# A change to a kernel

A Trainium2 kernel in Tile for eight cores. Each change is traced through the code before it is run; then its result is given, and at the end why.

## The inputs

From the reference program:

~~~python
D_MODEL = 1024
BATCH = 1
SEQ = 512
DEPTH = 2
N_MIXERS = 2
MEM_LEN = 256
EPS = 1e-6
A_HEADS = 12
A_KV_HEADS = 2
A_HEAD_DIM = 64
WINDOW = 128
BLOCK = 128
N_BUCKETS = 32
MAX_DISTANCE = 128
B_QK_HEADS = 3
B_V_HEADS = 6
B_HEAD_DIM = 128
B_CONV = 4
CHUNK = 64
X_HEADS = 4
X_HEAD_DIM = 64
D_FF = 2816
FFN_CONV = 3
A_Q = A_HEADS * A_HEAD_DIM
A_KV = A_KV_HEADS * A_HEAD_DIM
X_Q = X_HEADS * X_HEAD_DIM
B_QK = B_QK_HEADS * B_HEAD_DIM
B_V = B_V_HEADS * B_HEAD_DIM
B_QKV = 2 * B_QK + B_V
IN_A = A_Q + 2 * A_KV + X_Q
IN_B = B_QKV + B_V + 2 * B_V_HEADS + X_Q
MIX_WIDTH = A_Q + X_Q
N_A_LAYERS = (DEPTH + 1) // 2
N_B_LAYERS = DEPTH // 2
kernel_name = "hybrid_swa_sink_deltanet_memxattn_convglu"
_drawn_inputs = setup_float32
def setup_float32(seed: int = 0) -> dict:
    key = jax.random.key(0)
    ks = jax.random.split(key, 24)
    f32 = jnp.float32
    def dense(k, shape, fan_in):
        return jax.random.normal(k, shape, f32) * (fan_in ** -0.5)
    def gain(k, shape):
        return 1.0 + 0.02 * jax.random.normal(k, shape, f32)
    dt = jnp.exp(jax.random.uniform(ks[13], (N_B_LAYERS, B_V_HEADS), f32,
                                    math.log(1e-3), math.log(1e-1)))
    return {
        'x': jax.random.normal(ks[0], (BATCH, SEQ, D_MODEL), f32),
        'mem': jax.random.normal(ks[1], (BATCH, MEM_LEN, D_MODEL), f32),
        'rel_bias': 0.5 * jax.random.normal(ks[2], (N_BUCKETS, A_HEADS), f32),
        'norm_mix_g': gain(ks[3], (DEPTH, D_MODEL)),
        'norm_mem_g': gain(ks[4], (DEPTH, D_MODEL)),
        'w_mem_kv': dense(ks[5], (DEPTH, D_MODEL, 2 * X_Q), D_MODEL),
        'w_out': dense(ks[6], (DEPTH, MIX_WIDTH, D_MODEL), MIX_WIDTH),
        'w_in_a': dense(ks[7], (N_A_LAYERS, D_MODEL, IN_A), D_MODEL),
        'sinks_a': 0.5 * jax.random.normal(ks[8], (N_A_LAYERS, A_HEADS), f32),
        'w_in_b': dense(ks[9], (N_B_LAYERS, D_MODEL, IN_B), D_MODEL),
        'conv_qkv_b': dense(ks[10], (N_B_LAYERS, B_CONV, B_QKV), B_CONV),
        'a_log_b': jnp.log(jax.random.uniform(ks[11], (N_B_LAYERS, B_V_HEADS), f32, 1.0, 16.0)),
        'dt_bias_b': dt + jnp.log(-jnp.expm1(-dt)),
        'out_norm_g_b': gain(ks[12], (N_B_LAYERS, B_HEAD_DIM)),
        'norm_ffn_g': gain(ks[14], (DEPTH, D_MODEL)),
        'w_gate_up': dense(ks[15], (DEPTH, D_MODEL, 2 * D_FF), D_MODEL),
        'ffn_conv_w': dense(ks[16], (DEPTH, FFN_CONV, D_FF), FFN_CONV),
        'ffn_conv_b': 0.02 * jax.random.normal(ks[17], (DEPTH, D_FF), f32),
        'w_down': dense(ks[18], (DEPTH, D_FF, D_MODEL), D_FF),
        'final_norm_g': gain(ks[19], (D_MODEL,)),
    }
def setup_float32(seed=0):
    import zlib
    import numpy as np
    out = dict(_drawn_inputs(seed))
    spreads = {}
    factors = {'norm_mix_g': 3.614,
     'norm_mem_g': 8.0,
     'sinks_a': 8.0,
     'out_norm_g_b': 23.719,
     'ffn_conv_b': 11.119,
     'final_norm_g': 8.057,
     'norm_ffn_g': 7.537}
    for name, (base, spread) in spreads.items():
        noise = np.random.default_rng([zlib.crc32(name.encode()), seed]).standard_normal(out[name].shape)
        drawn = base * np.exp(spread * noise) if base else spread * noise
        out[name] = jnp.asarray(drawn.astype(out[name].dtype))
    for name, factor in factors.items():
        out[name] = (out[name] * factor).astype(out[name].dtype)
    return out
def setup_inputs():
    return {k: jnp.asarray(v).astype(jnp.bfloat16) for k, v in setup_float32(0).items()}
~~~

## The kernel

This version passes the check below. Parts that the changes do not touch are left out, as marked.

~~~python
import math
import ml_dtypes
import numpy as np
from concourse import bass, mybir
from concourse.kernels.custom_comms import mesh
BF = mybir.dt.bfloat16
F32 = mybir.dt.float32
ACT = mybir.ActivationFunctionType
ALU = mybir.AluOpType
ENG = mybir.EngineType
AXX = mybir.AxisListType.X
GROUPS = [list(range(8))]
# ... lines 13 to 28 left out
def _consts():
    i = np.arange(128)
    ident = np.eye(128)
# ... lines 32 to 53 left out
def _body(tc, ins, outs):
    nc = tc.nc
    V, S, P, T = nc.vector, nc.scalar, nc.gpsimd, nc.tensor
# ... lines 57 to 73 left out
    ):
        cur = [sb]
        def t_(shape, dt=BF, name=None, tag=None, pool=None):
            return (pool or cur[0]).tile(shape, dt, name=name, tag=tag or name)
        def ps(shape=(128, 512), dt=F32):
            full = pp.tile([128, 512 if dt == F32 else 1024], dt, name="ps", tag="ps")
            n = int(np.prod(shape[1:]))
            v = full[: shape[0], :n]
            if len(shape) == 3:
                v = v.rearrange("p (a b) -> p a b", a=shape[1])
            return v
# ... lines 85 to 87 left out
        ident, blk, ones = cb[:, 0:128], cb[:, 128:256], cb[:, 256:384]
# ... lines 89 to 91 left out
        def warm(n):
            for _ in range(n):
                T.matmul(wps[:], wz[:, 0:128], wz[:], start=True, stop=True)
        SP = nc.sync
# ... lines 96 to 110 left out
        S.dma_start(out=cb[:], in_=cb_d[:, :])
        S.dma_start(out=gv[0:16, :], in_=ins["norm_mix_g"][:, :].rearrange("l (k p) -> (l k) p", p=128))
        S.dma_start(out=gv[16:32, :], in_=ins["norm_mem_g"][:, :].rearrange("l (k p) -> (l k) p", p=128))
        P.dma_start(out=rb[0:32, :], in_=ins["rel_bias"][:, :])
        P.dma_start(out=oh[:], in_=oh_d[:, :])
        P.dma_start(out=gv[32:48, :], in_=ins["norm_ffn_g"][:, :].rearrange("l (k p) -> (l k) p", p=128))
        P.dma_start(out=gv[48:56, :], in_=ins["final_norm_g"][:].rearrange("(k p) -> k p", p=128))
        P.dma_start(out=sk[:], in_=ins["sinks_a"][0:1, :].to_broadcast([128, 12]))
        SP.dma_start(out=xo[:], in_=xin[0, bass.ds(pid * 64, 64), :])
        SP.dma_start(out=xh[0:64, :], in_=xin[0, bass.ds(((pid + 6) % 8) * 64, 64), :])
        SP.dma_start(out=xh[64:128, :], in_=xin[0, bass.ds(((pid + 7) % 8) * 64, 64), :])
        SP.dma_start(out=vm[:], in_=valid_d[bass.ds(pid, 1), :])
# ... lines 123 to 132 left out
        P.dma_start(out=cv[0:12, :], in_=fw[:, :, 0:256].rearrange("l j (c p) -> l j c p", p=128))
        P.dma_start(out=cv[12:18, 0:96], in_=fw[:, :, 256:352])
        P.dma_start(out=cv[18:22, :], in_=fb[:, 0:256].rearrange("l (c p) -> l c p", p=128))
        P.dma_start(out=cv[22:24, 0:96], in_=fb[:, 256:352])
        SP.dma_start(out=cv[24:28, :], in_=cq[0, :, bass.ds(hq_ * 128, 128)])
        SP.dma_start(out=cv[28:32, :], in_=cq[0, :, bass.ds(hq_ * 128 + 384, 128)])
        SP.dma_start(out=cv[32:36, :], in_=cq[0, :, bass.ds(h_ * 128 + 768, 128)])
        P.dma_start(out=cv[36:37, :], in_=ins["out_norm_g_b"][:, :])
        SP.dma_start(out=ab[:, 0:1], in_=ins["a_log_b"][0:1, bass.ds(h_, 1)].to_broadcast([128, 1]))
        SP.dma_start(out=ab[:, 1:2], in_=ins["dt_bias_b"][0:1, bass.ds(h_, 1)].to_broadcast([128, 1]))
# ... lines 143 to 156 left out
        def gcol(which, l, n):
            o = {"mix": 0, "mem": 16, "ffn": 32, "fin": 48}[which] + 8 * l
            return gT[:, o : o + 8].unsqueeze(2).to_broadcast([128, 8, n])
# ... lines 160 to 163 left out
        for q4 in range(2):
            p_k = ps((128, 4, 192), BF)
# ... lines 166 to 172 left out
        for h2 in range(2):
# ... lines 174 to 209 left out
        SP.dma_start(out=cb2[:], in_=cb2_d[:, :])
        SP.dma_start(out=cf[:], in_=cf_d[:, :])
# ... lines 212 to 215 left out
        eps = t_([128, 1], F32, name="eps", pool=sb)
        V.memset(eps[:], EPS)
        S.preload_act_table_set(EXPSET)
        def rstd_tok(x, n, nm, pool=None):
# ... lines 220 to 226 left out
        hT0 = t_([128, 8, 64], F32, name="hT0", tag="hA", pool=sb)
# ... lines 228 to 246 left out
        p_k = ps((128, 192))
# ... lines 248 to 260 left out
        for jt, n, rc in ((0, 128, rh), (1, 64, ro)):
# ... lines 262 to 269 left out
        def q_proj(p_q, c0, n):
            for c in range(c0, c0 + n):
                o = c * 128 if c < 6 else 1024 + (c - 6) * 128
                for k in range(8):
                    for u in range(2):
                        T.matmul(
                            p_q[:, c - c0, :], wa[:, k, o : o + 128], hl[:, k, u, 128:192], start=k + u == 0, stop=k + u == 8
                        )
        def q_evac(p_q, moves, n):
            for dp, ds0, sp_ in moves:
                V.tensor_tensor(
                    qbd[dp, ds0 : ds0 + n, dp], p_q[sp_, 0:n, :], rq[dp].unsqueeze(1).to_broadcast([64, n, 64]), ALU.mult
                )
        cT = t_([128, 37], F32, name="cT", pool=sb)
        c_ps = ps((128, 37), BF)
        T.transpose(c_ps, cv[:], ident[0:37, 0:37])
        V.tensor_copy(cT[:], c_ps)
        CS = (128, 128, 96)
# ... lines 288 to 290 left out
        for i in range(3):
            for j in range(4):
                r = 24 + i * 4 + j
                P.tensor_scalar(dq[:, i, j, :], ident, cT[:, r : r + 1], 0.5, ALU.mult, ALU.mult)
        mg1 = t_([128, 8, 1, 256], name="mg1", tag="ev20", pool=sb)
        for k in range(8):
            P.tensor_scalar(mg1[:, k, 0, :], memr[:, k, :], gT[:, 24 + k : 25 + k], None, ALU.mult)
# ... lines 298 to 303 left out
        for k in range(8):
            g = gT[:, 16 + k : 17 + k]
            V.tensor_scalar(mg0[:, k, 0, :], memr[:, k, :], g, None, ALU.mult)
            V.scalar_tensor_tensor(mg0[:, k, 1, :], memr[:, k, :], g, mg0[:, k, 0, :], ALU.mult, ALU.subtract)
        p_r = ps((128, 256))
        for i in range(2):
            T.matmul(p_r[:, i * 128 : i * 128 + 128], rm[i][:].to_broadcast([128, 128]), identf[:], start=True, stop=True)
        mrow = t_([128, 256], F32, name="mrow", pool=sb)
        V.tensor_copy(mrow[:], p_r)
        memK = [t_([128, 2, 256], F32 if l == 0 else BF, name=f"memK{l}", pool=sb) for l in range(2)]
        memV = [t_([128, 2, 256], name=f"memV{l}", pool=sb) for l in range(2)]
        def mem_k(l, mg):
# ... lines 316 to 321 left out
            V.tensor_tensor(memK[l][:], pk, mrow[:].unsqueeze(1).to_broadcast([128, 2, 256]), ALU.mult)
        def mem_v(l, mg):
            pv = ps((128, 2, 256))
            for i in range(2):
                for k in range(8):
# ... lines 327 to 349 stand in the diff
                n = min(3, npair - c0)
                for kt, w in ((0, 128), (1, width - 128)):
                    p_t = ps((128, n, 128), BF)
                    for c in range(n):
                        T.transpose(p_t[0:w, c, :], pr[:, c0 + c, kt * 128 : kt * 128 + w], ident)
                    (V.tensor_copy if kt == 0 else copy2)(pT[0:w, kt, c0 : c0 + n, :], p_t[0:w])
            return pT
        mix0 = t_([128, 8, 64], name="mix0", pool=sb)
        sc = []
        for i in range(3):
            p_ = ps((128, 2, 193))
            T.matmul(p_, blk, bt[:, 2 * i : 2 * i + 2, :], start=True, stop=False)
            T.matmul(p_, ones[0:1, :], vm[:].unsqueeze(1).to_broadcast([1, 2, 193]), start=False, stop=False)
            for j in range(2):
                T.matmul(p_[:, j, 0:192], qbd[:, 2 * i + j, :], kd[:], start=False, stop=j == 1)
            sc.append(p_)
        pr = softmax("sa", sc, 192, 1)
        q_proj(p_qx, 6, 2)
# ... lines 368 to 378 stand in the diff
                for kt in range(2):
                    T.matmul(po[:, c, :], memV[l][:, kt, c * 128 : c * 128 + 128], pT[:, kt, c, :], start=kt == 0, stop=kt == 1)
            V.tensor_copy(mix[0:64, 6:8, :], po[0:64, :, 0:64])
            copy2(mix[64:128, 6:8, :], po[64:128, :, 64:128])
        prx = cross_scores(0, qbd[:, 6:8, :])
        mem_v(0, mg0)
        for g0 in (0, 3):
# ... lines 386 to 389 left out
            V.tensor_copy(mix0[r, 0:3, :], po[0:64, :, 0:64])
            S.copy(mix0[r, 3:6, :], po[64:128, :, 64:128])
        def w_out_part(l, p_, mix, ks, first, last, fs=range(8)):
# ... lines 393 to 410 stand in the diff
                incs = [
                    cc.remote_dma_broadcast_einops(o, i, remote_sem=sem, **pat) for sem, (o, i, pat) in zip(cc.sems, parts)
                ]
# ... lines 414 to 449 stand in the diff
        P.memset(gs[:, :, 0:2], 0.0)
# ... lines 451 to 457 stand in the diff
            def proj(p_, c, u, ks):
                n = CS[c]
                for k in ks:
# ... lines 461 to 467 stand in the diff
                w = [cT[0:n, cw(l, j, c) : cw(l, j, c) + 1] for j in range(3)]
                V.tensor_scalar(u[0:n, :], gs[0:n, c, 2:514], w[2], None, ALU.mult)
                V.scalar_tensor_tensor(u[0:n, :], gs[0:n, c, 1:513], w[1], u[0:n, :], ALU.mult, ALU.add)
# ... lines 471 to 476 stand in the diff
                proj(p_, c, 1, range(8))
                V.tensor_tensor(act[0:n, c, :], p_, sg[0:n, c, :], ALU.mult)
            pg = [ps((CS[c], 512)) for c in range(3)]
# ... lines 480 to 484 left out
            if mid is not None:
                mid(g)
# ... lines 487 to 491 left out
            conv(2)
            up(1)
# ... lines 494 to 500 stand in the diff
                rc = t_([128, 8, (b - a) * 64], name=f"{nm}rc{i}", tag=f"rc{i}", pool=sb)
                parts.append((rc, ds_))
                pd = [ps((128, 8, 64)) for _ in range(a, b)]
                for cs in ((0, 1), (2,)):
                    for f in range(a, b):
                        for c in cs:
                            n = CS[c]
                            T.matmul(
                                pd[f - a], wd[l][0:n, c, f * 128 : f * 128 + 128], act[0:n, c, :], start=c == 0, stop=c == 2
# ... lines 510 to 524 stand in the diff
            src = ins["w_in_b"][0, :, :].rearrange("(k p) n -> p k n", p=128)
            after(
                SP.dma_start(out=wb[:, :, 640:652], in_=src[:, :, 2304:2316], allow_slow_non_contiguous=True),
                gate,
            )
            SP.dma_start(out=wb[:, :, 384:640], in_=src[:, :, 2316:2572])
# ... lines 531 to 548 stand in the diff
        P.memset(ep2[:], 128.0 * EPS * EPS)
        xbd = t_([128, 2, 128], name="xbd")
        P.memset(xbd[:], 0.0)
        p_ = ps((128, 2, 64))
        for c in range(2):
# ... lines 554 to 572 stand in the diff
        qT, kT, vT = qkv[:, 0, :], qkv[:, 1, :], qkv[:, 2, :]
        sqk = t_([128, 512], name="sqk")
        sqq = t_([128, 512], name="sqq")
        th = t_([128, 3, 512], F32, name="th")
        def projB(p_, i, ks):
            for k in ks:
                g = T.matmul(p_, wb[:, k, i * 128 : i * 128 + 128], rhs2[k], start=k == 0, stop=k == 7)
            return g
        def convB(p_, i, js, a=0, b=512):
            for j in js:
                T.matmul(p_, dq[:, i, j, :], qs[:, i, a + j : b + j], start=j == 0, stop=j == 3)
        def silu(i, p_, a=0, b=512):
            S.activation(th[:, i, a:b], p_, ACT.Tanh)
            V.scalar_tensor_tensor(qkv[:, i, a:b], th[:, i, a:b], 1.0, p_, ALU.add, ALU.mult)
        p_k, p_q = ps(), ps()
        g = projB(p_k, 1, range(8))
# ... lines 589 to 593 left out
        for e in range(2):
            r = slice(64 * e, 64 * e + 64)
            src = bar[:].rearrange("p (n e) i -> p e i n", e=2)[:, e]
            V.tensor_scalar(sp[r, 0, :], src[:, 0, :], -1.0, None, ALU.mult)
            V.tensor_scalar(sp[r, 1, :], src[:, 1, :], ab[0:64, 1:2], None, ALU.add)
        ea = t_([128, 1], F32, name="ea")
        S.activation(ea[:], ab[:, 0:1], ACT.Exp)
        S.activation(sa[:], sp[:], ACT.Abs)
        S.activation(sa[:], sa[:], ACT.Exp, scale=-1.0)
        S.activation(sa[:], sa[:], ACT.Ln, bias=1.0)
        S.preload_act_table_set(TANHSET)
        V.tensor_scalar(sp[:], sp[:], 0.0, None, ALU.max)
        V.tensor_tensor(sp[:], sp[:], sa[:], ALU.add)
        gg = t_([128, 4], F32, name="gg")
        V.tensor_scalar(gg[:], sp[:, 1, :], ea[:], -1.0, ALU.mult, ALU.mult)
        p_g = ps((128, 2, 4))
        T.matmul(p_g[:, 0, :], U, gg[:], start=True, stop=True)
# ... lines 611 to 625 stand in the diff
        for h in range(2):
            silu(1, p_ck[h], 256 * h, 256 * h + 256)
            r = slice(256 * h, 256 * h + 256)
            V.tensor_tensor(sqk[:, r], qkv[:, 1, r], qkv[:, 1, r], ALU.mult)
        DA = t_([128, 4, 128], name="DA")
        for n in range(4):
            T.matmul(p_ra[:, n, :], kwl[:, n : n + 1].to_broadcast([128, 128]), identf[:], start=False, stop=n == 3)
        for n in range(4):
            S.activation(DA[:, n, :], p_ra[:, n, :], ACT.Exp, bias=csn[:, n : n + 1])
        NT_ = 2
        AT = t_([128, 4, 128], name="AT")
        LT = [t_([128, 4, 128], name=f"LT{lv}") for lv in range(7)]
        Tt, Tn = [None] * NT_, [None] * NT_
        id2 = ident.unsqueeze(1).to_broadcast([128, 2, 128])
# ... lines 640 to 642 left out
        half = t_([128, 4], F32, name="half")
        P.memset(half[:], 0.5)
        def lt(lv, cs, eng):
            o = 256 + lv * 128
            eng.tensor_tensor(
                LT[lv][:, cs, :], AT[:, cs, :], cb2[:, o : o + 128].unsqueeze(1).to_broadcast([128, 2, 128]), ALU.mult
            )
        for h in range(NT_):
            cs = slice(2 * h, 2 * h + 2)
            p_kk = ps((128, 3, 128))
            for n in range(2):
                c = slice((2 * h + n) * 128, (2 * h + n) * 128 + 128)
                T.matmul(p_kk[:, n, :], kT[:, c], kT[:, c], start=True, stop=True)
            for n in range(2):
                c = slice((2 * h + n) * 128, (2 * h + n) * 128 + 128)
                T.matmul(p_kk[:, 2, n : n + 1], sqk[:, c], ones[:, 0:1], start=True, stop=True)
            V.tensor_scalar(sse[:, cs], p_kk[:, 2, 0:2], EPS, None, ALU.add)
            V.reciprocal(r2[:, cs], sse[:, cs])
            for n in (2 * h, 2 * h + 1):
                V.scalar_tensor_tensor(
                    AT[:, n, :], p_kk[:, n - 2 * h, :], r2[:, n : n + 1], DA[:, n, :], ALU.mult, ALU.mult
# ... lines 664 to 676 stand in the diff
            p_t = ps((128, 2, 128))
            T.matmul(p_t, ident, id2, start=True, stop=False)
            for n in range(2):
                T.matmul(p_t[:, n, :], LT[0][:, 2 * h + n, :], ident, start=False, stop=n == 1)
            (V.tensor_copy if h == 0 else S.copy)(Tn[h][:], p_t)
        def level(lv, mid=None, end=None):
            last = lv == 6
            X = [None] * NT_
            for h in range(NT_):
                X[h] = t_([128, 2, 128], name=f"X{h}_{lv}", tag=f"X{h}_{lv % 2}")
                px = ps((128, 2, 128))
                T.matmul(px, ident, id2, start=True, stop=False)
                for n in range(2):
                    T.matmul(px[:, n, :], LT[lv][:, 2 * h + n, :], Tn[h][:, n, :], start=False, stop=n == 1)
                (V.tensor_copy if h == 0 or last else S.copy)(X[h][:], px)
            if mid:
                mid()
            for h in range(NT_):
                Tn2 = t_([128, 2, 128], name=f"Tn{h}_{lv}", tag=f"Tn{h}_{lv % 2}")
                py = ps((128, 2, 128))
                for n in range(2):
                    T.matmul(py[:, n, :], Tt[h][:, n, :], X[h][:, n, :], start=True, stop=True)
                (V.tensor_copy if h == 0 or last else S.copy)(Tn2[:], py)
                if not last:
                    Tt2 = t_([128, 2, 128], name=f"Tt{h}_{lv}", tag=f"Tt{h}_{lv % 2}")
# ... lines 702 to 708 stand in the diff
                end()
        EQ = t_([128, 4, 128], name="EQ")
# ... lines 711 to 718 left out
        dc = t_([128, 4], F32, name="dc")
        kwc = t_([128, 4], F32, name="kwc")
# ... lines 721 to 726 stand in the diff
            if nm not in hold:
                hold[nm] = ps(*a)
            return hold[nm]
        def kt_transposes():
            p_ = bank("kt", (128, 4, 128), BF)
            for n in range(4):
                T.transpose(p_[:, n, :], kT[:, n * 128 : n * 128 + 128], ident)
        def gg_rows(ns):
            p_ = bank("rg", (128, 4, 128))
            for n in ns:
                T.matmul(p_[:, n, :], gg[:, n : n + 1].to_broadcast([128, 128]), U, start=True, stop=True)
        def kq():
            p_ = bank("kq", (128, 4, 128))
            for n in range(4):
                c = slice(n * 128, n * 128 + 128)
                T.matmul(p_[:, n, :], kT[:, c], qT[:, c], start=True, stop=True)
        def v_transposes():
            p_ = bank("vt", (128, 4, 128), BF)
            for n in range(4):
                T.transpose(p_[:, n, :], vT[:, n * 128 : n * 128 + 128], ident)
        def v_proj(ks):
            projB(bank("v"), 2, ks)
        def gates():
            S.activation(zt[:], p_z, ACT.Tanh, scale=0.5)
            S.activation(beta[:], sp[:, 0, :], ACT.Exp, scale=-1.0)
            S.activation(dc[:], gc[:, 1, :], ACT.Exp)
            S.activation(ktc[:], ktc[:], ACT.Exp)
            S.activation(kwc[:], kwl[:], ACT.Exp)
            V.scalar_tensor_tensor(zs[:], zt[:], 1.0, p_z, ALU.add, ALU.mult)
            P.tensor_tensor(rn[:], sse[:], half[:], ALU.pow)
            P.tensor_tensor(beta[:], beta[:], rn[:], ALU.mult)
            P.tensor_tensor(ktc[:], ktc[:], r2[:], ALU.mult)
            P.tensor_scalar(kwc[:], kwc[:], -1.0, None, ALU.mult)
        def kt_evac():
            S.copy(ktb[:], hold["kt"])
            P.tensor_tensor(ktok[:], ktb[:], ktc[:].unsqueeze(2).to_broadcast([128, 4, 128]), ALU.mult)
            P.tensor_tensor(kw[:], ktb[:], kwc[:].unsqueeze(2).to_broadcast([128, 4, 128]), ALU.mult)
            for n in (1, 2):
                P.tensor_scalar(dcI[:, n - 1, :], ident, dc[:, n : n + 1], None, ALU.mult)
        def dq_mask():
            for n in range(4):
                V.scalar_tensor_tensor(
                    dqe[:, n, :], hold["rg"][:, n, :], gc[:, 0, n : n + 1], cb2[:, 0:128], ALU.subtract, ALU.add
                )
        def eq_exp():
            S.activation(EQ[:], hold["rg"], ACT.Exp)
        def conv(i, js):
            convB(bank(f"c{i}"), i, js)
        gates()
        v_proj((0, 1))
# ... lines 777 to 783 stand in the diff
            silu(0, hold["c0"])
        level(3, q_end, lambda: (kt_transposes(), gg_rows((0, 1))))
        kt_evac()
        level(4, lambda: (gg_rows((2, 3)), conv(2, (0, 1))), lambda: conv(2, (2, 3)))
        silu(2, hold["c2"])
        dq_mask()
        eq_exp()
        P.tensor_tensor(qd[:], qT.rearrange("p (n t) -> p n t", n=4), EQ[:], ALU.mult)
        level(5, kq, v_transposes)
        S.activation(DQ[:], dqe[:], ACT.Exp)
        S.preload_act_table_set(EXPSET)
        V.tensor_tensor(vb[:], hold["vt"], beta[:].unsqueeze(2).to_broadcast([128, 4, 128]), ALU.mult)
        level(6)
        for n in range(4):
            V.scalar_tensor_tensor(aT[:, n, :], hold["kq"][:, n, :], r2[:, n : n + 1], DQ[:, n, :], ALU.mult, ALU.mult)
# ... lines 799 to 802 left out
        for h in range(2):
# ... lines 804 to 806 left out
            (S.copy if h else V.tensor_copy)(Ys[:, 2 * h : 2 * h + 2, :], p_y)
        for h in range(2):
# ... lines 809 to 811 left out
            S.copy(GT[:, 2 * h : 2 * h + 2, :], p_gt)
        Sb = [t_([128, 128], name=f"Sb{n}") for n in range(4)]
        p_s = [ps((128, 128)) for _ in range(2)]
# ... lines 815 to 817 left out
        T.matmul(p_n, ident, dcI[:], start=True, stop=False)
        for n in range(1, 3):
            T.matmul(p_n[:, n - 1, :], kw[:, n, :], Ys[:, n, :], start=False, stop=n == 2)
        S.copy(NT[:], p_n)
        p_h = ps((128, 3, 128))
        T.matmul(p_h, ident, qd[:, 1:4, :], start=True, stop=False)
        for n in range(1, 4):
            T.matmul(p_h[:, n - 1, :], kw[:, n, :], GT[:, n, :], start=False, stop=n == 3)
        S.copy(H[:], p_h)
        S.activation(sqq[:], qT, ACT.Square, scale=128.0 * EPS**0.5)
# ... lines 828 to 830 left out
        p_o = [ps((128, 2, 128)) for _ in range(2)]
        p_n2 = [ps((128, 256)) for _ in range(2)]
# ... lines 833 to 841 left out
        def o_sq(h):
            r = slice(2 * h, 2 * h + 2)
            T.matmul(p_n2[h], ones, sqq[:, 256 * h : 256 * h + 256], start=True, stop=False)
            S.activation(osq[:, r, :], p_o[h], ACT.Square)
            T.matmul(p_n2[h], ones, osq[:, r, :].rearrange("p n t -> p (n t)"), start=False, stop=True)
        def o_norm(h):
            r = slice(2 * h, 2 * h + 2)
            S.activation(
                orr[:, r, :], p_n2[h].rearrange("p (n t) -> p n t", n=2), ACT.Ln, scale=1.0 / 128, bias=ep2[:]
            )
            S.activation(orr[:, r, :], orr[:, r, :], ACT.Exp, scale=-0.5)
            V.scalar_tensor_tensor(of[:, r, :], p_o[h], cT[:, 36:37], orr[:, r, :], ALU.mult, ALU.mult)
# ... lines 854 to 860 left out
        o_sq(1)
        o_norm(0)
# ... lines 863 to 899 stand in the diff
~~~

## The check

Each version is built for the chip and then run in the instruction-level simulator with its race detector on. The run must end, and the outputs must be finite and agree with the reference within bounds. A version can fail by a data race, a semaphore race, a deadlock, NaN or inf, wrong values, a read of memory that it has not written, or a refusal by the build. The simulator fills memory that was never written with NaN and refuses most reads of bytes that still belong to an earlier tile. Tile gives a tile its slot at its first write; tiles of one tag take their slots in the order in which the code first writes them, while other ready work may be reordered; a deadlock over slots is found when the kernel is built. The race detector takes semaphore waits and drains, with what follows from them, as order. Queue order serves between TensorE's matmuls and transposes, except in the row-tile case below; on another engine it does not order a compute instruction's write after an earlier compute instruction's read, whatever the distance. It also counts as data races, when nothing orders them, two engines on one PSUM bank and 32-partition quadrant, reads included; two matmuls from different row tiles of one tiling mode into one bank and quadrant; and two Pool instructions in which different Q7 cores both read or both write the same 16 partitions, the cores being counted from each operand's start partition. A wait on an engine's compute instruction covers its earlier compute instructions. Most reads of SBUF or PSUM bytes last written under another tensor's name are refused, padding included.

## Change 1, to the kernel above

~~~diff
--- before.py
+++ after.py
@@ -327,23 +327,26 @@
                     T.matmul(pv[:, i, :], mg[:, k, 0, i * 128 : i * 128 + 128], wmk[l][:, k, 256:512], start=k == 0, stop=k == 7)
             for i in range(2):
                 S.activation(memV[l][:, i, :], pv[:, i, :], ACT.Copy, scale=rm[i][:])
-        def softmax(nm, banks, width, ext):
+        def softmax(nm, banks, width, ext, defer=False):
             npair = 2 * len(banks)
             nmx = t_([128, npair], F32, name=nm + "m")
             den = t_([128, npair], F32, name=nm + "d")
             rec = t_([128, npair], F32, name=nm + "r")
             pr = t_([128, npair, width + ext], name=nm + "p")
+            def fin(i=0):
+                b = slice(2 * i, 2 * i + 2)
+                V.reciprocal(rec[:, b], den[:, b])
+                for c in (2 * i, 2 * i + 1):
+                    V.tensor_scalar(pr[:, c, 0:width], pr[:, c, 0:width], rec[:, c : c + 1], None, ALU.mult)
             for i, sc in enumerate(banks):
                 b = slice(2 * i, 2 * i + 2)
                 V.tensor_reduce(nmx[:, b], sc, AXX, ALU.max, negate=True)
                 for j in range(2):
                     c = 2 * i + j
                     S.activation(pr[:, c, :], sc[:, j, :], ACT.Exp, bias=nmx[:, c : c + 1], accum_out=den[:, c : c + 1])
-                V.reciprocal(rec[:, b], den[:, b])
-                for j in range(2):
-                    c = 2 * i + j
-                    V.tensor_scalar(pr[:, c, 0:width], pr[:, c, 0:width], rec[:, c : c + 1], None, ALU.mult)
-            return pr
+                if not defer:
+                    fin(i)
+            return (pr, fin) if defer else pr
         def transpose_p(nm, pr, npair, width, copy2=S.copy):
             pT = t_([128, 2, npair, 128], name=nm + "pT")
             for c0 in range(0, npair, 3):
@@ -368,11 +371,11 @@
         q_evac(p_qx, ((L_, 6, L_), (H_, 6, H_)), 2)
         mem_k(0, mg0)
         pT = transpose_p("sa", pr, 6, 192)
-        def cross_scores(l, qb):
+        def cross_scores(l, qb, defer=False):
             p_ = ps((128, 2, 256))
             for c in range(2):
                 T.matmul(p_[:, c, :], qb[:, c, :], memK[l][:, c, :], start=True, stop=True)
-            return softmax(f"xa{l}", [p_], 256, 0)
+            return softmax(f"xa{l}", [p_], 256, 0, defer)
         def cross_pv(l, pT, mix, copy2=S.copy):
             po = ps((128, 2, 128))
             for c in range(2):
@@ -393,18 +396,15 @@
             for f in fs:
                 for k in ks:
                     T.matmul(
-                        p_[:, f, :],
+                        p_[f // 4][:, f % 4, :],
                         wo[l][:, k, f * 128 : f * 128 + 128],
                         mix[:, k, :],
-                        start=first and f == 0 and k == ks[0],
-                        stop=last and f == 7 and k == ks[-1],
+                        start=first and f % 4 == 0 and k == ks[0],
+                        stop=last and f % 4 == 3 and k == ks[-1],
                     )
         HALVES = ((0, 4), (4, 8))
-        def add_h(p_, hin, nm):
-            hout = t_([128, 8, 64], F32, name=nm, tag="hB" if nm in ("h1", "h3") else "hA", pool=sb)
-            for a, b in HALVES:
-                V.tensor_tensor(hout[:, a:b, :], hin[:, a:b, :], p_[:, a:b, :], ALU.add)
-            return hout
+        def h_tile(nm):
+            return t_([128, 8, 64], F32, name=nm, tag="hB" if nm in ("h1", "h3") else "hA", pool=sb)
         AG, A2A = {"repeat": "R p f -> S p R f"}, {"rearrange": "R P S F -> S P R F"}
         def exchange(parts):
             with tc.collective(replica_groups=GROUPS, shared_outs=[p[0] for p in parts], sems=len(parts)) as cc:
@@ -414,36 +414,48 @@
                 for sem, inc, p in zip(cc.sems, incs, parts):
                     cc.wait_inc(sem, inc, acquire=[p[0]])
         pTx = transpose_p("xa0", prx, 2, 256)
-        p_w = ps((128, 8, 64))
+        class Norm:
+            def __init__(self, nm, ev_tag, g):
+                self.g = g
+                self.sq = t_([128, 8, 64], name=nm + "sq", tag="nsq", pool=sb)
+                self.hg = t_([128, 8, 64], name=nm + "hg", tag="nhg", pool=sb)
+                self.r = t_([128, 64], F32, name=nm + "r", tag="nr", pool=sb)
+                self.rr = t_([128, 8, 64], F32, name=nm + "rr", tag="nrr", pool=sb)
+                self.ev = [t_([128, 8, 256], name=f"{nm}ev{q}", tag=f"{ev_tag}{q}", pool=sb) for q in range(2)]
+                self.outs = [self.ev[0][:], self.ev[1][:], self.rr[:]]
+                self.p = ps((128, 64))
+                self.rhs = [self.ev[k // 4][:, :, (k % 4) * 64 : (k % 4) * 64 + 64] for k in range(8)]
+            def feed(self, h, a, b):
+                V.tensor_tensor(self.hg[:, a:b, :], h[:, a:b, :], self.g[:, a:b, :], ALU.mult)
+                S.activation(self.sq[:, a:b, :], h[:, a:b, :], ACT.Square)
+            def sums(self, a, b):
+                for k in range(a, b):
+                    T.matmul(self.p, ones, self.sq[:, k, :], start=k == 0, stop=k == 7)
+            def norm(self):
+                S.activation(self.r[:], self.p, ACT.Ln, scale=1.0 / 1024, bias=eps[:])
+                S.activation(self.r[:], self.r[:], ACT.Exp, scale=-0.5)
+            def half(self, q):
+                return (self.ev[q][:], self.hg[:, 4 * q : 4 * q + 4, :].rearrange("p k t -> p (k t)"), AG)
+            def parts(self):
+                return [self.half(0), self.half(1), (self.rr[:], self.r[:], AG)]
+        def w_out_norm(l, p_w, mix, ks, hin, nm, st):
+            h = h_tile(nm)
+            for q, (a, b) in enumerate(HALVES):
+                w_out_part(l, p_w, mix, ks, False, True, range(a, b))
+                V.tensor_tensor(h[:, a:b, :], hin[:, a:b, :], p_w[q], ALU.add)
+                st.feed(h, a, b)
+            st.sums(0, 8)
+            st.norm()
+            return h
+        p_w = [ps((128, 4, 64)) for _ in range(2)]
         w_out_part(0, p_w, mix0, [0, 1, 2, 3, 4, 5], True, False, range(4))
         cross_pv(0, pTx, mix0)
-        w_out_part(0, p_w, mix0, [0, 1, 2, 3, 4, 5], False, False, range(4, 8))
-        w_out_part(0, p_w, mix0, [6, 7], False, True)
-        h1 = add_h(p_w, hT0, "h1")
-        def norm_gather(h, g, nm, pieces, ev_tag, idle, extra=None):
-            sq = t_([128, 8, 64], name=nm + "sq", tag="nsq", pool=sb)
-            hg = t_([128, 8, 64], F32, name=nm + "hg", tag="nhg", pool=sb)
-            p_ = ps((128, 64))
-            for a, b in pieces:
-                S.activation(sq[:, a:b, :], h[:, a:b, :], ACT.Square)
-                for k in range(a, b):
-                    T.matmul(p_, ones, sq[:, k, :], start=k == 0, stop=k == 7)
-            V.tensor_tensor(hg[:], h[:], g, ALU.mult)
-            r = t_([128, 64], F32, name=nm + "r", tag="nr", pool=sb)
-            S.activation(r[:], p_, ACT.Ln, scale=1.0 / 1024, bias=eps[:])
-            S.activation(r[:], r[:], ACT.Exp, scale=-0.5)
-            warm(idle)
-            hn = t_([128, 8, 64], name=nm, pool=sb)
-            evh = [t_([128, 8, 256], name=f"{nm}ev{q}", tag=f"{ev_tag}{q}", pool=sb) for q in range(2)]
-            for q, (a, b) in enumerate(HALVES):
-                V.tensor_tensor(hn[:, a:b, :], hg[:, a:b, :], r[:].unsqueeze(1).to_broadcast([128, 4, 64]), ALU.mult)
-            exchange(
-                [(evh[q][:], hn[:, a:b, :].rearrange("p k t -> p (k t)"), AG) for q, (a, b) in enumerate(HALVES)]
-                + (extra(hn) if extra else [])
-            )
-            return hn, [evh[k // 4][:, :, (k % 4) * 64 : (k % 4) * 64 + 64] for k in range(8)]
+        w_out_part(0, p_w, mix0, [0, 1, 2, 3, 4, 5], True, False, range(4, 8))
         prep_g(32, 56)
-        _, rhs1 = norm_gather(h1, gcol("ffn", 0, 64), "hn1", HALVES, "ev1", 2)
+        st = Norm("hn1", "ev1", gcol("ffn", 0, 64))
+        h1 = w_out_norm(0, p_w, mix0, [6, 7], hT0, "h1", st)
+        warm(2)
+        exchange(st.parts())
         pa.__exit__(None, None, None)
         cur[0] = sb
         gs = t_([128, 3, 514], name="gs")
@@ -451,7 +463,7 @@
         mem_k(1, mg1)
         mem_v(1, mg1)
         PIECES = ((0, 4), (4, 6), (6, 8))
-        def ffn(l, rhs, hin, nm, mid=None):
+        def ffn(l, rhs, rr, hin, nm, make, mid=None):
             S.preload_act_table(ACT.Silu)
             act = t_([128, 3, 512], name=nm + "act", tag="fact", pool=sb)
             sg = t_([128, 3, 512], name=nm + "sg", tag="fsg", pool=sb)
@@ -461,7 +473,7 @@
                     i = T.matmul(p_, wg[l][:, k, u, c * 128 : c * 128 + n], rhs[k], start=k == 0, stop=k == 7)
                 return i
             def gate(c, p_):
-                S.copy(gs[0 : CS[c], c, 2:514], p_)
+                V.tensor_tensor(gs[0 : CS[c], c, 2:514], p_, rr[0 : CS[c]], ALU.mult)
             def conv(c):
                 n = CS[c]
                 u = t_([128, 512], F32, name=f"{nm}u{c}", tag=f"fu{c % 2}", pool=sb)
@@ -471,6 +483,7 @@
                 V.scalar_tensor_tensor(u[0:n, :], gs[0:n, c, 0:512], w[0], u[0:n, :], ALU.mult, ALU.add)
                 b = 18 + l * 2 + c if c < 2 else 22 + l
                 S.activation(sg[0:n, c, :], u[0:n, :], ACT.Silu, bias=cT[0:n, b : b + 1])
+                P.tensor_tensor(sg[0:n, c, :], sg[0:n, c, :], rr[0:n], ALU.mult)
             def up(c):
                 n = CS[c]
                 p_ = ps((n, 512))
@@ -494,7 +507,7 @@
             S.preload_act_table_set(EXPSET)
             up(2)
             pr = [ps((128, b - a, 64)) for a, b in PIECES]
-            hout = t_([128, 8, 64], F32, name=nm, tag="hA", pool=sb)
+            hout = h_tile(nm)
             parts = []
             for i, (a, b) in enumerate(PIECES):
                 ds_ = t_([128, 8, (b - a) * 64], name=f"{nm}ds{i}", tag=f"ds{i}", pool=sb)
@@ -510,15 +523,37 @@
                             )
                 for f in range(b - a):
                     (V.tensor_copy if f % 2 == 0 else S.copy)(ds_[:, :, f * 64 : f * 64 + 64], pd[f])
-            exchange([(rc[:], ds_[:], A2A) for rc, ds_ in parts])
-            for i, (a, b) in enumerate(PIECES):
-                rc = parts[i][0]
-                for r in range(8):
-                    T.matmul(pr[i], ident, rc[:, r, :], start=r == 0, stop=r == 7)
-                V.tensor_tensor(hout[:, a:b, :], hin[:, a:b, :], pr[i], ALU.add)
-                if i < 2:
-                    warm(2)
-            return hout
+            nx = make()
+            with tc.collective(
+                replica_groups=GROUPS, shared_outs=[rc[:] for rc, _ in parts] + nx.outs, sems=3 + len(nx.outs)
+            ) as cc:
+                sent = []
+                def send(o, i, pat):
+                    sem = cc.sems[len(sent)]
+                    inc = cc.remote_dma_broadcast_einops(o, i, remote_sem=sem, **pat)
+                    sent.append((sem, inc, o))
+                def arrived(i):
+                    sem, inc, o = sent[i]
+                    cc.wait_inc(sem, inc, acquire=[o])
+                for rc, ds_ in parts:
+                    send(rc[:], ds_[:], A2A)
+                for i, (a, b) in enumerate(PIECES):
+                    rc = parts[i][0]
+                    arrived(i)
+                    for r in range(8):
+                        T.matmul(pr[i], ident, rc[:, r, :], start=r == 0, stop=r == 7)
+                    V.tensor_tensor(hout[:, a:b, :], hin[:, a:b, :], pr[i], ALU.add)
+                    nx.feed(hout, a, b)
+                    if i < 2:
+                        warm(2)
+                    if i == 0:
+                        send(*nx.half(0))
+                send(*nx.half(1))
+                for part in nx.tail():
+                    send(*part)
+                for i in range(3, len(sent)):
+                    arrived(i)
+            return hout, nx
         wb = t_([128, 8, 652], name="wb", tag="wowb", pool=sb)
         wzb = t_([128, 8, 768], name="wzb", tag="big", pool=sb)
         def load_b(gate):
@@ -531,18 +566,35 @@
             SP.dma_start(out=wzb[:], in_=src[:, :, 1536:2304])
             for i, off in enumerate((hq_ * 128, hq_ * 128 + 384, h_ * 128 + 768)):
                 SP.dma_start(out=wb[:, :, i * 128 : i * 128 + 128], in_=src[:, :, bass.ds(off, 128)])
-        h2 = ffn(0, rhs1, h1, "h2", load_b)
-        bal = t_([64, 8, 2], F32, name="bal", pool=sb)
-        bar = t_([64, 8, 2], F32, name="bar", pool=sb)
-        def logits(hn):
-            p_ = ps((64, 16))
-            for k in range(8):
-                T.matmul(p_[:, 0:12], hn[:, k, :], wb[:, k, 640:652], start=k == 0, stop=k == 7)
-            ba = p_[:, 0:12].rearrange("p (i h) -> p h i", i=2)
-            V.tensor_copy(bal[:, 0:6, :], ba)
-            V.tensor_copy(bal[:, 6:8, :], ba[:, 0:2, :])
-            return [(bar[:], bal[:], A2A)]
-        hn2, rhs2 = norm_gather(h2, gcol("mix", 1, 64), "hn2", PIECES, "ev2", 4, logits)
+        class NormB(Norm):
+            def __init__(self):
+                super().__init__("hn2", "ev2", gcol("mix", 1, 64))
+                self.bal = t_([64, 8, 2], F32, name="bal", pool=sb)
+                self.bar = t_([64, 8, 2], F32, name="bar", pool=sb)
+                self.r64 = t_([64, 1], F32, name="r64", pool=sb)
+                self.hn = t_([128, 8, 64], name="hn2", pool=sb)
+                self.outs.append(self.bar[:])
+                self.pl = ps((64, 16))
+            def tail(self):
+                for k in range(8):
+                    T.matmul(self.pl[:, 12:13], self.sq[:, k, :], ones[:, 0:1], start=k == 0, stop=False)
+                for k in range(8):
+                    T.matmul(self.pl[:, 0:12], self.hg[:, k, :], wb[:, k, 640:652], start=False, stop=k == 7)
+                self.sums(0, 8)
+                S.activation(self.r64[:], self.pl[:, 12:13], ACT.Ln, scale=1.0 / 1024, bias=eps[0:64, :])
+                S.activation(self.r64[:], self.r64[:], ACT.Exp, scale=-0.5)
+                self.norm()
+                ba = self.pl[:, 0:12].rearrange("p (i h) -> p h i", i=2)
+                V.tensor_scalar(self.bal[:, 0:6, :], ba, self.r64[:], None, ALU.mult)
+                V.tensor_copy(self.bal[:, 6:8, :], self.bal[:, 0:2, :])
+                for a, b in HALVES:
+                    V.tensor_tensor(
+                        self.hn[:, a:b, :], self.hg[:, a:b, :], self.r[:].unsqueeze(1).to_broadcast([128, 4, 64]), ALU.mult
+                    )
+                return [(self.rr[:], self.r[:], AG), (self.bar[:], self.bal[:], A2A)]
+        h2, st = ffn(0, st.rhs, st.rr[:].rearrange("p r t -> p (r t)"), h1, "h2", NormB, load_b)
+        hn2, rhs2, bar = st.hn, st.rhs, st.bar
+        rr2 = st.rr[:].rearrange("p r t -> p (r t)")
         pb = tc.sbuf_pool(name="pb", bufs=1, reuse_waits="tile")
         cur[0] = pb.__enter__()
         ep2 = t_([128, 1], F32, name="ep2")
@@ -554,19 +606,17 @@
             for k in range(8):
                 T.matmul(p_[:, c, :], wb[:, k, 384 + c * 128 : 512 + c * 128], hn2[:, k, :], start=k == 0, stop=k == 7)
         V.tensor_scalar(xbd[0:64, :, 0:64], p_[0:64, :, :], 0.125, None, ALU.mult)
-        S.mul(xbd[64:128, :, 64:128], p_[64:128, :, :], 0.125)
+        V.tensor_scalar(xbd[64:128, :, 64:128], p_[64:128, :, :], 0.125, None, ALU.mult)
         p_z = ps((128, 6, 64))
         def z_proj(cs):
             for c in cs:
                 for k in range(8):
                     T.matmul(p_z[:, c, :], wzb[:, k, c * 128 : c * 128 + 128], hn2[:, k, :], start=k == 0, stop=k == 7)
-        z_proj((0, 1, 2))
         mix1 = t_([128, 8, 64], name="mix1", pool=sb)
-        prx = cross_scores(1, xbd)
-        z_proj((3, 4, 5))
+        z_proj((0, 1))
+        prx, prx_fin = cross_scores(1, xbd, True)
         p_ra = ps((128, 4, 128))
         T.matmul(p_ra, ident, cb2[:, 128:256].unsqueeze(1).to_broadcast([128, 4, 128]), start=True, stop=False)
-        warm(2)
         qs = t_([128, 3, 515], name="qs")
         P.memset(qs[:, :, 0:3], 0.0)
         qkv = t_([128, 3, 512], name="qkv")
@@ -611,15 +661,15 @@
         T.matmul(p_g[:, 1, :], Of, gg[:], start=True, stop=True)
         gc = t_([128, 2, 4], F32, name="gc")
         kwl = t_([128, 4], F32, name="kwl")
-        V.tensor_copy(qs[:, 1, 3:259], p_k[:, 0:256])
+        V.tensor_tensor(qs[:, 1, 3:259], p_k[:, 0:256], rr2[:, 0:256], ALU.mult)
         V.tensor_copy(gc[:], p_g)
         V.tensor_tensor(kwl[:], gc[:, 0, :], sp[:, 0, :], ALU.subtract)
-        V.tensor_copy(qs[:, 1, 259:515], p_k[:, 256:512])
+        V.tensor_tensor(qs[:, 1, 259:515], p_k[:, 256:512], rr2[:, 256:512], ALU.mult)
         csn = t_([128, 4], F32, name="csn")
         V.tensor_scalar(csn[:], gc[:, 0, :], -1.0, None, ALU.mult)
         ktc = t_([128, 4], F32, name="ktc")
         V.tensor_tensor(ktc[:], gc[:, 1, :], gc[:, 0, :], ALU.subtract)
-        projB(p_q, 0, range(2))
+        z_proj((2, 3, 4, 5))
         p_ck = [ps((128, 256)) for _ in range(2)]
         convB(p_ck[0], 1, range(4), 0, 256)
         convB(p_ck[1], 1, range(4), 256, 512)
@@ -664,13 +714,13 @@
                 )
             lt(0, cs, V)
             Tt[h] = t_([128, 2, 128], name=f"Tt{h}_0", tag=f"Tt{h}_0")
-            V.tensor_tensor(Tt[h][:], LT[0][:, cs, :], id2, ALU.add)
-            lt(1, cs, V)
+            lt(1, cs, P)
+            P.tensor_tensor(Tt[h][:], LT[0][:, cs, :], id2, ALU.add)
         for lv in (2, 3, 4, 5, 6):
             for h in range(NT_):
                 lt(lv, slice(2 * h, 2 * h + 2), P)
-        projB(p_q, 0, range(2, 8))
-        S.copy(qs[:, 0, 3:515], p_q)
+        projB(p_q, 0, range(8))
+        V.tensor_tensor(qs[:, 0, 3:515], p_q, rr2, ALU.mult)
         for h in range(NT_):
             cs = slice(2 * h, 2 * h + 2)
             Tn[h] = t_([128, 2, 128], name=f"Tn{h}_0", tag=f"Tn{h}_0")
@@ -702,7 +752,7 @@
                     pz = ps((128, 2, 128))
                     for n in range(2):
                         T.matmul(pz[:, n, :], X[h][:, n, :], Tt[h][:, n, :], start=True, stop=True)
-                    (S.copy if h == 0 else V.tensor_copy)(Tt2[:], pz)
+                    (S.copy if h == 0 or lv in (1, 2) else V.tensor_copy)(Tt2[:], pz)
                     Tt[h] = Tt2
                 Tn[h] = Tn2
             if end:
@@ -721,6 +771,7 @@
         beta = t_([128, 4], F32, name="beta")
         dcI = t_([128, 2, 128], name="dcI")
         zt = t_([128, 6, 64], F32, name="zt")
+        vraw = t_([128, 512], F32, name="vraw")
         zs = t_([128, 6, 64], name="zs")
         hold = {}
         def bank(nm, *a):
@@ -777,7 +828,8 @@
         level(1, lambda: v_proj((2, 3)), lambda: v_proj((4, 5)))
         def v_end():
             v_proj((6, 7))
-            S.copy(qs[:, 2, 3:515], hold["v"])
+            S.copy(vraw[:], hold["v"])
+            P.tensor_tensor(qs[:, 2, 3:515], vraw[:], rr2, ALU.mult)
         level(2, v_end, lambda: conv(0, (0, 1)))
         def q_end():
             conv(0, (2, 3))
@@ -863,37 +915,69 @@
         o_norm(1)
         om = t_([128, 8, 64], name="om")
         exchange([(om[:], of[:].rearrange("p n (a t) -> p (n a) t", a=2), A2A)])
-        p_w = ps((128, 8, 64))
+        p_w = [ps((128, 4, 64)) for _ in range(2)]
+        prx_fin()
         pTx = transpose_p("xa1", prx, 2, 256, V.tensor_copy)
         cross_pv(1, pTx, mix1, V.tensor_copy)
         w_out_part(1, p_w, mix1, [6, 7], True, False)
-        warm(4)
+        warm(2)
         V.scalar_tensor_tensor(mix1[:, 0:6, :], om[:, 0:6, :], 0.5, zs[:], ALU.mult, ALU.mult)
-        w_out_part(1, p_w, mix1, [0, 1, 2, 3, 4, 5], False, True)
-        h3 = add_h(p_w, h2, "h3")
         pb.__exit__(None, None, None)
         cur[0] = sb
-        _, rhs3 = norm_gather(h3, gcol("ffn", 1, 64), "hn3", HALVES, "ev1", 12)
-        h4 = ffn(1, rhs3, h3, "h4")
-        sq = t_([128, 8, 64], name="fsq", tag="nsq", pool=sb)
-        hg = t_([128, 8, 64], name="fhg", pool=sb)
-        p_f = [ps((64, 4, 128), BF) for _ in range(2)]
-        p_ss = ps((64, 8))
-        for a, b in PIECES:
-            S.activation(sq[:, a:b, :], h4[:, a:b, :], ACT.Square)
-            V.tensor_tensor(hg[:, a:b, :], h4[:, a:b, :], gcol("fin", 0, 64)[:, a:b, :], ALU.mult)
-            for k in range(a, b):
-                T.matmul(p_ss[:, 0:1], sq[:, k, :], ones[:, 0:1], start=k == 0, stop=k == 7)
-                T.transpose(p_f[k // 4][:, k % 4, :], hg[:, k, :], ident)
-        rc_ = t_([64, 1], F32, name="frc", pool=sb)
-        S.activation(rc_[:], p_ss[:, 0:1], ACT.Ln, scale=1.0 / 1024, bias=eps[0:64, :])
-        S.activation(rc_[:], rc_[:], ACT.Exp, scale=-0.5)
-        fin = [t_([64, 512], name=f"fin{q}", pool=sb) for q in range(2)]
-        evf = [t_([64, 8, 512], name=f"evf{q}", tag="big" if q else "wowb", pool=sb) for q in range(2)]
-        V.tensor_scalar(fin[0][:], p_f[0].rearrange("p a b -> p (a b)"), rc_[:], None, ALU.mult)
-        S.activation(fin[1][:], p_f[1].rearrange("p a b -> p (a b)"), ACT.Copy, scale=rc_[:])
-        exchange([(evf[q][:], fin[q][:], AG) for q in range(2)])
+        st = Norm("hn3", "ev1", gcol("ffn", 1, 64))
+        h3 = w_out_norm(1, p_w, mix1, [0, 1, 2, 3, 4, 5], h2, "h3", st)
+        warm(8)
+        exchange(st.parts())
+        class NormF:
+            def __init__(self):
+                self.sq = t_([128, 8, 64], name="fsq", tag="nsq", pool=sb)
+                self.hg = t_([128, 2, 2, 2, 64], name="fhg", tag="nhg", pool=sb)
+                self.fin = [t_([128, 2, 128], name=f"fin{q}", pool=sb) for q in range(2)]
+                self.ev = [t_([128, 8, 256], name=f"evf{q}", tag=f"ev1{q}", pool=sb) for q in range(2)]
+                self.r = t_([128, 1], F32, name="frc", pool=sb)
+                self.rr = t_([128, 8], F32, name="frr", pool=sb)
+                self.p = ps((128, 8))
+                self.outs = [self.ev[0][:], self.ev[1][:], self.rr[:].unsqueeze(2)]
+                self.ds = [ps((128, 2, 128), BF) for _ in range(2)]
+            def feed(self, h, a, b):
+                gf = gcol("fin", 0, 64)[:, a:b, :]
+                if b - a == 4:
+                    V.tensor_tensor(
+                        self.hg[:, a // 4].rearrange("p j g t -> p g j t"),
+                        h[:, a:b, :].rearrange("p (g j) t -> p g j t", g=2),
+                        gf.rearrange("p (g j) t -> p g j t", g=2),
+                        ALU.mult,
+                    )
+                else:
+                    V.tensor_tensor(self.hg[:, a // 4, :, (a % 4) // 2, :], h[:, a:b, :], gf, ALU.mult)
+                S.activation(self.sq[:, a:b, :], h[:, a:b, :], ACT.Square)
+            def half(self, q):
+                for j in range(2):
+                    T.transpose(self.ds[q][:, j, :], self.hg[:, q, j].rearrange("p g t -> p (g t)"), ident)
+                V.tensor_copy(self.fin[q][:], self.ds[q])
+                return (self.ev[q][:], self.fin[q][:].rearrange("p j f -> p (j f)"), AG)
+            def tail(self):
+                for k in range(8):
+                    T.matmul(
+                        self.p[:, 0:1],
+                        self.sq[:, k, :].unsqueeze(1).to_broadcast([128, 2, 64]),
+                        ones[:, 0:1],
+                        start=k == 0,
+                        stop=k == 7,
+                    )
+                S.activation(self.r[:], self.p[:, 0:1], ACT.Ln, scale=1.0 / 1024, bias=eps[:])
+                S.activation(self.r[:], self.r[:], ACT.Exp, scale=-0.5)
+                return [(self.rr[:].unsqueeze(2), self.r[:], AG)]
+        h4, st = ffn(1, st.rhs, st.rr[:].rearrange("p r t -> p (r t)"), h3, "h4", NormF)
         for q in range(2):
-            SP.dma_start(
-                out=out[0, :, 512 * q : 512 * q + 512].rearrange("(r t) f -> t r f", t=64), in_=evf[q][:]
-            )
+            o = t_([128, 8, 256], name=f"fo{q}", tag=f"ev2{q}", pool=sb)
+            for r in range(8):
+                if q == 1 and r in (2, 4, 6):
+                    S.activation(o[:, r, :], st.ev[q][:, r, :], ACT.Copy, scale=st.rr[:, r : r + 1])
+                else:
+                    V.tensor_scalar(o[:, r, :], st.ev[q][:, r, :], st.rr[:, r : r + 1], None, ALU.mult)
+            for g in range(2):
+                f0 = 512 * q + 256 * g
+                SP.dma_start(
+                    out=out[0, :, f0 : f0 + 256].rearrange("(r t) f -> t r f", t=64), in_=o[64 * g : 64 * g + 64]
+                )
~~~

### Trace

1. Hunks in order.
 - `softmax`: normalisation moves into `fin(i)`, optionally deferred.
 - `cross_scores`: gains `defer`.
 - `w_out_part`: `p_w` becomes two PSUM tiles of (128,4,64). `add_h` becomes `h_tile` (tags hA, hB).
 - `norm_gather` becomes `Norm`: tags nsq, nhg (now BF), nr, new nrr, and ev.
 - `ffn`: `gate` and `sg` take `rr`. The A2A and the next norm's gather share one collective with 3+len(outs) semaphores.
 - `NormB`: new PSUM `pl`, plus `r64` and `hn`.
 - Layer B: `z_proj` split, qs evacuations multiplied by `rr2`, `lt(1)` and `Tt` on Pool, new `vraw`.
 - Tail: `pb` closes earlier, and `NormF` and the output scaling are new.

2. `softmax`. With three banks and no defer, `fin(0..2)` uses slices 0:2, 2:4 and 4:6 right after each bank's two exponentials write `den`, as the old loop did. In the deferred case, does anything read `pr` unnormalised? `prx_fin()` stands immediately before `transpose_p("xa1", prx, ...)`, the only reader printed, and before `pb.__exit__`. Its default i=0 covers both pairs of the single bank. This closes.

3. Accumulation in `p_w`. Layer 0: the first call, fs 0..3, starts at f=0, k=0, which clears the bits of bank 0. f=1..3 find clear bits and overwrite, and later k add. `range(4, 8)` with first=True starts at f=4 on the other bank. ks [6,7] then adds with first=False. Layer 1: the call over all fs has f=0 and f=4 start with k=6, then [0..5] adds. The Trainium skill's PSUM page says one `first_mm` clears the whole bank on the written quadrants, so one start per bank is required, and there is exactly one. `V.tensor_tensor(h..., p_w[q])` reads half 0 while TensorE fills half 1, in a different bank.

4. Norm algebra. The gathered value is h·g without the rsqrt, and `rr` carries each token's factor. The sum matmul has `ones` as lhsT, so every partition holds the same r, and `rr` viewed as (r t) lines up with the 512 tokens of `rhs`. Gate: p·rr precedes the token convolution, which is the right side of it. Up: sg·rr then p·sg is linear. c=2 uses `rr[0:96]` against 96 rows. Pool's operands `sg` and `rr` are both SBUF, so Pool never meets PSUM. The two zero columns of `gs` are untouched.

5. Reuse of nhg, nr and nrr: can hn2's `feed` overwrite hn1's `hg` while the gather still reads it? Tile tracks the DMA's read of the tile. Beyond that, hn2's first feed follows `arrived(0)`, which needs A2A data from every peer, and each peer computed that from the gathered hn1. For hn2's `rr`, the earlier readers are the gate products and sg·rr; both feed `act`, hence `ds_`, sent by the same collective. `rr2` is read in layer B by the qs products, all ancestors of the om exchange that precedes hn3. Nothing overlaps.

6. The collective in `ffn`. B: outs are ev0, ev1, rr, bar, so 7 semaphores. Sent order: 0,1,2 = A2A; 3 = half(0) at i=0; 4 = half(1); 5 = rr; 6 = bar. `arrived(0)`, `(1)` and `(2)` index existing entries, and the last loop waits on 3..6. F: 6 semaphores, sent 0..5, waits 3..5. Each transfer has its own semaphore, so no wait can be met by another's increments. Could cores wait in a ring? half(0) depends only on piece 0, whose senders have all issued A2A first, with the same order on every core. All destinations are in `shared_outs`, their slots' old readers being finished matmuls. How `tc.collective` treats compute placed inside it is not printed.

7. half(0) contents. Norm sends `hg[:, 0:4]`, 256 columns, complete after PIECES[0]=(0,4). half(1) comes after (4,6) and (6,8). No unwritten bytes leave.

8. `NormB.tail`. Column 12 starts at k=0 and clears the bank's bits on quadrants 0 and 1 (M=64). Columns 0:12 with start=False first overwrite on clear bits, then add. `r64` is per token partition, matching the 64 rows of logits. `bal` 0:6 is scaled, 6:8 copied from it. `hn` gets all eight k before `p_` and `z_proj` read it.

9. `z_proj` split. Each c starts with k=0 in the shared bank. This clears bits, not data, and every earlier c is finished, so data of c=0,1 survive c=2..5. All six are written before `gates()`. `p_q` is now first written after the `p_kk` tiles, so it holds its slot for less time. `p_ra` keeps its own bank until its later adds.

10. Layer B evacuations. `p_k` halves use `rr2` 0:256 and 256:512; `p_q` uses all 512. v: S copies PSUM to `vraw`, Pool multiplies in SBUF into `qs[:, 2]`, and `conv(2)` comes only at level 4. `lt(1, cs, P)` and `Tt` on Pool read `AT`, `LT[0]`, `ident` and `cb2`, all SBUF from partition 0, so each core keeps its own 16 partitions. Their consumers are the level-1 matmuls.

11. `NormF` indices. f=4q+2g+j. (0,4): g-j split, out view p g j t, three free dimensions. (4,6) gives `hg[:,1,:,0]`, (6,8) gives `hg[:,1,:,1]`. The transpose puts row 64g+t, column p into `ds[q][:, j]`; the feature is 512q+256g+128j+p. The store takes `o[64g:64g+64]` to f0=512q+256g, width 256 = (j p). That matches. The sum matmul's lhsT `sq` broadcast [128,2,64] gives M=128, so r repeats for both g. `frr[:, r:r+1]` is then the scalar for rank r.

12. Banks and space. In NormF's collective the tiles by first write are pr0, ds0, pr1, pr2, ds1, p, each evacuated by work depending on no later tile, so no slot ring forms. Space: nrr adds 2048 B and `vraw` 2048 B. hn1 and hn3 remove 2048, nhg 1024, fhg 1024 and fin 1024, leaving a small net drop. fo and evf reuse the 4 KiB ev slots, whose old readers ended earlier.

13. `pb` closes before `w_out_norm`. Its operands include `mix1` (pool sb), `p_w`, `h2` and the `Norm` tiles (pool sb), and `zs`, `om` are last read on the line before. No use survives the close.

14. Weighing. No step leads to a failure. The riskiest new access is the remote write into nrr and ev inside the merged collective; the `shared_outs` list with one semaphore per transfer and `arrived(i)` closes it. Residual doubt sits in compute placed inside the collective and in the extra bf16 rounding of `hg`, which is small. The forecast is a pass.

Verdict before the run: it passes the check (chance of passing: 76 in 100).

### Result

The version was refused by the build.

~~~text
AssertionError: matmul: the stationary operand (lhsT) lowers to [[512, 128], [0, 2], [1, 64]], which must be a [K, M] pattern with exactly one free dimension (got 3 dims including the partition dim); slice or rearrange lhsT so its free dims merge (the compiler back end: "RHS AP can only have one free dimension")
~~~

## Trying a fix

The message refuses a stationary operand that lowers to [[512, 128], [0, 2], [1, 64]]. The partition step 512 is 8 * 64, one row of `fsq`; [0, 2] is the added repeat and [1, 64] the tokens. That is `self.sq[:, k, :].unsqueeze(1).to_broadcast([128, 2, 64])`, the lhsT in `NormF.tail`. The two free dimensions have steps 0 and 1, so they cannot merge. Step 11 accepted the repeat as M=128 without asking whether lhsT can hold it. The change wrote it to give `frc` each token's factor on both partition halves, for g = 0 and 1. A repair must keep that layout. Summing over plain `self.sq[:, k, :]` gives 64 rows; VectorE can copy the finished factors to partitions 64 to 127, as the kernel already does from `bar` into `sp`. This needs no larger `nsq` tile. The other printed broadcast, `kwl[:, n : n + 1]`, and the transposes' `(g t)` views have one free dimension.

~~~diff
--- before.py
+++ after.py
@@ -960,12 +960,13 @@
                 for k in range(8):
                     T.matmul(
-                        self.p[:, 0:1],
-                        self.sq[:, k, :].unsqueeze(1).to_broadcast([128, 2, 64]),
+                        self.p[0:64, 0:1],
+                        self.sq[:, k, :],
                         ones[:, 0:1],
                         start=k == 0,
                         stop=k == 7,
                     )
-                S.activation(self.r[:], self.p[:, 0:1], ACT.Ln, scale=1.0 / 1024, bias=eps[:])
-                S.activation(self.r[:], self.r[:], ACT.Exp, scale=-0.5)
+                S.activation(self.r[0:64, :], self.p[0:64, 0:1], ACT.Ln, scale=1.0 / 1024, bias=eps[0:64, :])
+                S.activation(self.r[0:64, :], self.r[0:64, :], ACT.Exp, scale=-0.5)
+                V.tensor_copy(self.r[64:128, :], self.r[0:64, :])
                 return [(self.rr[:].unsqueeze(2), self.r[:], AG)]
         h4, st = ffn(1, st.rhs, st.rr[:].rearrange("p r t -> p (r t)"), h3, "h4", NormF)
~~~

The lhsT is now [128, 64] with one free dimension, and the matmul writes and ScalarE reads only partitions 0 to 63 of `p`. The copy fills the other half of `frc` before its send, so all 128 rows are written. No tile or bank is added. The build stopped at this matmul, so the rest of the final collective, its one-column gather and the output scaling are still untested; that is the main doubt. Chance of passing: 68 in 100.

The patched version passed the check.

The run confirms that the one-free-dimension lhsT builds and that the final collective and output scaling pass; the patched version was not run on a chip. The patch cures the fault. It gives up the one 128-row sum for a VectorE copy before the send of `frc`. "The other printed broadcast, `kwl[:, n : n + 1]`" is false: `rm[i][:]` and `gg[:, n : n + 1]` are broadcast as lhsT too, each with one free dimension.

## Why change 1 failed

The build's rule decides the case: lhsT must be a [K, M] pattern with exactly one free dimension. Two free dimensions merge only where the outer step equals the extent of the inner one, which here would need a step of 64. Before the change the final norm kept its tokens on 64 partitions: `p_ss` took plain `sq[:, k, :]` as lhsT, one contiguous run, and `rc_` had 64 rows, so no repeat was needed.

On a chip. The build refuses this version, so no program exists and nothing reaches a chip.

The trace in hindsight. Step 11 went wrong. It met the very operand, "lhsT `sq` broadcast [128,2,64] gives M=128, so r repeats for both g", and tested only what the values would be. It took the element count of 128 as enough and never wrote out the steps. Step 6 is also wrong in a detail that does not decide the case: it calls the old readers of all the destinations' slots "finished matmuls", but the slot of `nrr` was last read by the `gate` products on VectorE and the `sg` products on Pool, as step 5 says.

Other broadcast stationary operands in the kernel gave a contrast: `rm[i][:].to_broadcast([128, 128])`, `kwl[:, n : n + 1].to_broadcast([128, 128])` and `gg[:, n : n + 1].to_broadcast([128, 128])` stretch a single column, which leaves one free dimension of step 0. The broadcasts with two free dimensions, such as `vm[:].unsqueeze(1).to_broadcast([1, 2, 193])` and `id2`, stand as moving operands.

Step 14's "No step leads to a failure" inherits that error, and its ranking never listed operand legality on TensorE.

To carry over. When a change puts a broadcast or rearranged view into a matmul's lhsT, write out its [step, count] pairs and check that the free dimensions merge into one. A broadcast of a single column to a [K, M] pattern, as in `to_broadcast([128, 128])`, keeps one free dimension; a repeat of a row of several elements does not.
